# A change to a kernel

A Trainium2 kernel in Tile. Each change is traced through the code before it is run; then its result is given, and at the end why.

## The inputs

From the reference program:

~~~python
D_MODEL = 1024
BATCH = 1
SEQ = 1024
DEPTH = 1
D_PLE = 256
CONV_WIDTH = 4
NORM_EPS = 1e-6
RG_WIDTH = D_MODEL // 2
RG_BLOCKS = 8
RG_BLOCK = RG_WIDTH // RG_BLOCKS
RG_C = 8.0
GDN_HEADS = 8
GDN_DK = 128
GDN_DV = 128
GDN_KEY = GDN_HEADS * GDN_DK
GDN_VAL = GDN_HEADS * GDN_DV
GDN_CHUNK = 64
S5_WIDTH = D_MODEL // 2
S5_GROUP = 16
S5_GROUPS = S5_WIDTH // S5_GROUP
S5_STATE = 64
D_MIX = RG_WIDTH + GDN_VAL + S5_WIDTH
N_IN = 2 * RG_WIDTH + 2 * GDN_KEY + 2 * GDN_VAL + 2 * GDN_HEADS + 2 * S5_WIDTH
kernel_name = 'hymba_style_rglru_gdn_s5_hybrid'
_first_inputs = setup_inputs
_narrow_inputs = setup_inputs
~~~

The reference program's inputs, by name, type and shape:

~~~text
x: float32 [1, 1024, 1024]
p: float32 [1, 1, 1024, 256]
norm_g: float32 [1, 1024]
w_in: float32 [1, 1024, 6160]
rg_conv_w: float32 [1, 4, 512]
rg_conv_b: float32 [1, 512]
rg_w_a: float32 [1, 8, 64, 64]
rg_b_a: float32 [1, 512]
rg_w_x: float32 [1, 8, 64, 64]
rg_b_x: float32 [1, 512]
rg_lambda: float32 [1, 512]
gdn_conv_w: float32 [1, 4, 3072]
gdn_a_log: float32 [1, 8]
gdn_dt_bias: float32 [1, 8]
gdn_norm_g: float32 [1, 128]
s5_a_re: float32 [1, 32, 64]
s5_a_im: float32 [1, 32, 64]
s5_b_re: float32 [1, 32, 64, 16]
s5_b_im: float32 [1, 32, 64, 16]
s5_c_re: float32 [1, 32, 16, 64]
s5_c_im: float32 [1, 32, 16, 64]
s5_d: float32 [1, 512]
s5_log_dt: float32 [1, 32]
s5_w_glu: float32 [1, 512, 512]
s5_b_glu: float32 [1, 512]
w_out: float32 [1, 2048, 1024]
ple_norm_g: float32 [1, 1024]
ple_w_gate: float32 [1, 1024, 1024]
ple_w_proj: float32 [1, 256, 1024]
final_norm_g: float32 [1024]
~~~

## The kernel

This version passes the check below. Parts that the changes do not touch are left out, as marked.

~~~python
from contextlib import ExitStack
from inspect import isgenerator
import numpy as np
import concourse.bacc as bacc
import concourse.bass as bass
import concourse.tile as tile
from concourse import bass_utils, mybir
F32 = mybir.dt.float32
F32R = mybir.dt.float32r
AF = mybir.ActivationFunctionType
ALU = mybir.AluOpType
PSUM = bass.MemoryType.PSUM
DMA = "dma"
PE, ACT, DVE, POOL = (getattr(mybir.EngineType, n) for n in ("PE", "Activation", "DVE", "Pool"))
SP = mybir.EngineType.SP
DRAM = bass.MemoryType.DRAM
P = 128
S = 1024
D = 1024
KB = D // P
NT = S // P
EPS = 1e-6
HEADS = 8
SQRT_2PI = 0.7978845608028654
ORDER = [(z[0], int(z[1])) for z in "x0 s0 e0 g0 x1 s1 e1 g1 x2 s2 e2 g2 x3 s3 e3 g3".split()]
BASE, GATES, TAB = 1, 2, 2
SLOTS = dict(raw=2, cy=1, kT=4, dec=2, AT=3, qT=2, AQ=2, vn=2, sz=2, XT=2, kd=1, on=1, sA=1, sW=1)
class Task:
    def __init__(self, gen, lane, room, ready, prio, after):
        self.gen, self.lane, self.room, self.ready, self.prio, self.after, self.done = gen, lane, room, ready, prio, after, False
        self.name = gen.__name__
class Trunk:
    FILL = 1
    PINNED = (PE, DVE, ACT, POOL, SP)
    AHEAD = 0.5
    def __init__(self, tc, ins, out, dbg=None):
        self.tc, self.nc, self.i, self.out = tc, tc.nc, ins, out
        self.dbg_aps = dbg or {}
        self.tasks, self.count, self.last = [], 0, {}
        self.wts, self.wtask, self.est = {}, {}, {}
        self.queue, self.cold, self.late = {}, 3.4, 0.0
        self.seen, self.free, self.table, self.mem, self.tags = 0, {}, "", {}, {}
        self.open = {}
        self.hleft, self.drains, self.cybusy, self.rawbusy = [4, 4], [], [], []
    @property
    def now(self):
        return self.free.get(PE, 0.0)
    def pin(self, ins):
        prev = self.last.get(ins.engine)
        if prev is not None:
            self.tc.add_manual_dep(ins, prev, mybir.DependencyInfo(
                mybir.DependencyClass.NoSync, mybir.DependencyReason.DATA), reason="order")
        self.last[ins.engine] = ins.name
    def operand(self, x):
        a = x.bass_ap
        t, off = a.tensor, a.offset
        if a.space == DRAM:
            return t, (0, 1, off, off + 1 + sum((n - 1) * abs(s) for s, n in x.ap))
        row = 1
        for z in t.shape[1:]:
            row *= z
        p0, f0 = a.start_partition(), off % row
        return t, (p0, p0 + x.ap[0][1], f0, f0 + 1 + sum((n - 1) * abs(s) for s, n in x.ap[1:]))
    @staticmethod
    def lag(u, v):
        if u == v:
            return {PE: 0.0, ACT: 0.14, DVE: 0.127, POOL: 0.1, DMA: 0.91}[u]
        return 0.91 if u == DMA else 0.26 if v == PE else 0.2
# ... lines 69 to 82 left out
    def account(self):
        code = self.nc.cur_bb.bb.instructions
        last = 0.0
        for ins in code[self.seen:]:
# ... lines 87 to 96 left out
            for w, t, r in acc:
# ... lines 98 to 111 left out
                for (u, ww, a0, a1, b0, b1), end in m.items():
                    if (w != ww or w and a1 > 1) and a0 < p1 and p0 < a1 and b0 < f1 and f0 < b1:
                        ready = max(ready, end + self.lag(u, unit))
            n = 1
# ... lines 116 to 141 left out
    def mm(self, **kw):
        self.nc.tensor.matmul(**kw)
    def tr(self, **kw):
        self.nc.tensor.transpose(**kw)
    def fill(self, **kw):
        self.mm(**kw)
        self.count += 1
        if self.count % self.FILL == 0:
            self.tick()
    def ps(self, pool, shape, reads=1):
        t = pool.tile(shape, F32, name=self.names[pool])
        self.open[t.name] = [pool, reads]
        return t
    def room(self, pool, n=1):
        return sum(p is pool for p, _ in self.open.values()) + n <= self.bufs[pool]
    def spawn(self, gen, lane, prio=1, after=(), room=None):
        t = Task(gen, lane, room, self.account(), prio, tuple(after))
        self.tasks.append(t)
        self.tasks.sort(key=lambda z: z.prio)
        return t
    def step(self, t):
# ... lines 163 to 166 left out
        t.after = ()
        try:
            y = next(t.gen)
            if isinstance(y, tuple):
                t.lane, t.room = y
            else:
                t.lane, t.room = y or t.lane, None
        except StopIteration:
            t.done = True
# ... lines 176 to 178 left out
    def when(self, t):
        if not all(a.done for a in t.after):
            return None
        if t.room is not None and not (t.room() if callable(t.room) else self.room(t.room)):
            return None
        ready = max([t.ready] + [a.ready for a in t.after])
        e = {"v": DVE, "a": ACT, "g": POOL}.get(t.lane)
        return ready if e is None else max(ready, self.free.get(e, 0.0) - self.AHEAD)
# ... lines 187 to 200 left out
    def wait(self, cond):
        while not cond():
            self.tick()
            if not cond():
                self.free[PE] = max(self.now, min(z for z in map(self.when, self.tasks) if z is not None))
    def need(self, *tasks):
        self.wait(lambda: all(t.done for t in tasks))
    def slot(self, tag, shape, name, dtype=F32):
        return self.wk.tile(shape, dtype, name=name, tag=tag, bufs=SLOTS[tag])
    def consts(self, pool):
        nc = self.nc
        c = pool.tile([P, P], F32, name="ident")
# ... lines 213 to 216 left out
        c = pool.tile([P, P], F32, name="ones")
        nc.gpsimd.memset(c, 1.0)
        self.ones = c
        c = pool.tile([P, P], F32, name="upper")
# ... lines 221 to 223 left out
    def load(self, pool, name, shape, src=None):
        t = pool.tile(shape, F32, name="c_" + name)
        self.nc.sync.dma_start(out=t, in_=self.i[name] if src is None else src)
        return t
    def rsqrt(self, pool, x, n, tag):
        v = self.nc.vector
        y = pool.tile([P, n], F32, name=tag + "y", bufs=2)
        t = pool.tile([P, n], F32, name=tag + "t", bufs=2)
        I = mybir.dt.int32
        v.tensor_scalar(out=y.bitcast(I), in0=x.bitcast(I), scalar1=1, scalar2=None, op0=ALU.logical_shift_right)
        v.tensor_scalar(out=y.bitcast(I), in0=y.bitcast(I), scalar1=-1, scalar2=0x5f3759df, op0=ALU.mult, op1=ALU.add)
        for _ in range(3):
            v.scalar_tensor_tensor(out=t, in0=y, scalar=-0.5, in1=y, op0=ALU.mult, op1=ALU.mult)
            v.tensor_tensor(out=t, in0=t, in1=x, op=ALU.mult)
            v.scalar_tensor_tensor(out=y, in0=t, scalar=1.5, in1=y, op0=ALU.add, op1=ALU.mult)
        return y
    def rstd_of(self, pool, ss, scale, eps, n, tag):
        x = pool.tile([P, n], F32, name=tag, bufs=2)
        self.nc.vector.tensor_scalar(out=x, in0=ss, scalar1=scale, scalar2=eps, op0=ALU.mult, op1=ALU.add)
        return self.rsqrt(pool, x, n, tag)
    def transpose4(self, src, q, pt):
        for k in range(4):
            t = 4 * q + k
            self.tr(out=pt[:, k, :], in_=src[:, t * P:(t + 1) * P], identity=self.ident)
    def transpose_split(self, src, hi, lo, pool):
        nc = self.nc
        for q in range(2):
            yield "pe", pool
            pt = self.ps(pool, [P, 4, P], 2)
            self.transpose4(src, q, pt)
            yield "a"
            ts = slice(4 * q, 4 * q + 4)
            nc.scalar.copy(out=hi[:, ts], in_=pt)
            yield "v"
            nc.vector.tensor_tensor(out=lo[:, ts], in0=pt, in1=hi[:, ts].bitcast(F32), op=ALU.subtract)
    def norm_x(self, hpool, sp, startup):
        nc = self.nc
        self.hhi = hpool.tile([P, KB, S], F32R, name="hhi")
        self.hlo = hpool.tile([P, KB, S], F32R, name="hlo")
        gb = self.slot("kd", [P, D], "gb")
        next(startup)
        xt, there = [], []
        for t, tag in enumerate(("dec", "dec", "AT", "AT", "raw", "raw", "qT", "qT")):
            xt.append(self.slot(tag, [P, D], "xt"))
            self.account()
# ... lines 269 to 272 left out
            if t in (1, 3):
                next(startup)
        def turn(x, t):
            tl = slice(t * P, (t + 1) * P)
            yield from self.transpose_split(x, self.hhi[:, :, tl], self.hlo[:, :, tl], self.psg)
            self.hleft[t // 4] -= 1
        def rows(t0, n):
            ss = sp.tile([P, n], F32, name=f"xss{t0}")
# ... lines 281 to 286 left out
            for t in range(n):
# ... lines 288 to 293 left out
                else:
                    yield "v"
                    nc.vector.scalar_tensor_tensor(out=x, in0=x, scalar=r[:, t:t + 1], in1=gb, op0=ALU.mult, op1=ALU.mult)
                self.spawn(turn(x, t0 + t), "pe", 0, room=self.psg)
        self.account()
        for t0, n in ((0, 2), (2, 2), (4, 4)):
            self.spawn(rows(t0, n), "a", 0, room=lambda t0=t0: there[t0] <= self.now)
    def weight(self, key):
        nc = self.nc
        src, kb = (self.i["s5_w_glu"][key[1]], 4) if isinstance(key, tuple) else (self.i["w_blk"][key], KB)
        raw = self.wp.tile([P, kb, P], F32, name="wraw", bufs=1)
        nc.sync.dma_start(out=raw, in_=src)
        yield "a"
        hi = self.wp.tile([P, kb, P], F32R, name="whi")
        lo = self.wp.tile([P, kb, P], F32R, name="wlo")
        nc.scalar.copy(out=hi, in_=raw)
        yield "g"
        nc.gpsimd.tensor_tensor(out=lo, in0=raw, in1=hi.bitcast(F32), op=ALU.subtract)
        self.wts[key] = hi, lo
    def fetch(self, key):
        self.wtask[key] = self.spawn(self.weight(key), "d", 0)
    def take(self, key):
        self.need(self.wtask[key])
        if key in self.follow:
            self.fetch(self.follow[key])
        return self.wts.pop(key)
    def drain(self, ps, evac, half):
        r = evac(ps, half, slice(512 * half, 512 * half + 512))
        if isgenerator(r):
            yield from r
    def psum(self):
        self.need(*self.drains[-2:-1])
        return self.psp.tile([P, 512], F32, name="pp")
    def project(self, blk, evac, room=None, then=None):
        whi, wlo = self.take(blk)
        for half in range(2):
# ... lines 330 to 333 left out
            for k in range(KB):
                for w, h in ((whi, self.hhi), (whi, self.hlo), (wlo, self.hhi)):
                    self.fill(out=ps, lhsT=w[:, k, :], rhs=h[:, k, sl], start=(n == 0), stop=(n == 3 * KB - 1))
                    n += 1
            self.drains.append(self.spawn(self.drain(ps, evac, half), "a", -1, self.drains[-1:], room))
            if then:
                then(half)
    def project_conv(self, blk, wconv, bias, act=None):
# ... lines 342 to 347 left out
        def conv(half):
            sl = slice(512 * half, 512 * half + 512)
            for j in (2, 1, 0):
                nc.vector.scalar_tensor_tensor(out=y[:, sl], in0=raw[:, j + sl.start:j + sl.stop], scalar=wconv[:, j:j + 1],
                                               in1=y[:, sl], op0=ALU.mult, op1=ALU.add)
                yield
            if act:
                yield "a"
                yield from act(y, raw, sl)
        def evac(ps, half, sl):
            if half == 0:
                nc.gpsimd.memset(raw[:, :3], 0.0)
            nc.scalar.copy(out=raw[:, 3 + 512 * half:3 + 512 * half + 512], in_=ps)
            yield
            if bias is None:
                nc.scalar.activation(out=y[:, sl], in_=ps, func=AF.Identity, scale=wconv[:, 3:4])
            else:
                nc.scalar.activation(out=y[:, sl], in_=ps, func=AF.Identity, scale=wconv[:, 3:4], bias=bias)
# ... lines 366 to 369 left out
    def gates(self, pool, keep):
        nc = self.nc
        v = nc.vector
        raw = pool.tile([P, KB, 16], F32, name="baraw")
# ... lines 374 to 386 left out
        for half in range(2):
            sl = slice(512 * half, 512 * half + 512)
            yield "pe", lambda: not self.hleft[half] and self.room(self.psa)
            ps = self.ps(self.psa, [32, 512])
            for k in range(KB):
# ... lines 392 to 402 left out
        b2 = pool.tile([P, NT, 32], F32, name="b2")
        v.tensor_copy(out=b2, in_=ps)
        ba = pool.tile([P, NT, 16], F32, name="ba")
        v.tensor_tensor(out=ba, in0=b2[:, :, 0:16], in1=b2[:, :, 16:32], op=ALU.add)
        NZ = 68
        z = pool.tile([P, NZ], F32, name="spz")
# ... lines 409 to 412 left out
        na = pool.tile([P, NZ], F32, name="spna")
        v.scalar_tensor_tensor(out=na, in0=z, scalar=-1.0, in1=z, op0=ALU.mult, op1=ALU.min)
        yield "a"
        e = pool.tile([P, NZ], F32, name="spe")
        nc.scalar.activation(out=e, in_=na, func=AF.Exp)
        ea = pool.tile([P, 8], F32, name="ea")
        nc.scalar.activation(out=ea, in_=alog, func=AF.Exp)
        th = pool.tile([P, NT, 8], F32, name="bth")
        nc.scalar.activation(out=th, in_=ba[:, :, 0:8], func=AF.Tanh, scale=0.5)
        yield "v"
        d = pool.tile([P, NZ], F32, name="spd")
        v.tensor_scalar(out=d, in0=e, scalar1=2.0, scalar2=None, op0=ALU.add)
        v.reciprocal(out=d, in_=d)
        s = pool.tile([P, NZ], F32, name="sps")
        v.tensor_tensor(out=s, in0=e, in1=d, op=ALU.mult)
        s2 = pool.tile([P, NZ], F32, name="sps2")
        v.tensor_tensor(out=s2, in0=s, in1=s, op=ALU.mult)
        q = pool.tile([P, NZ], F32, name="spq")
# ... lines 431 to 437 left out
        sp = pool.tile([P, NZ], F32, name="sp")
        v.scalar_tensor_tensor(out=sp, in0=q, scalar=2.0, in1=z, op0=ALU.mult, op1=ALU.add)
        g = pool.tile([P, 8, NT], F32, name="gg")
        v.scalar_tensor_tensor(out=g, in0=sp[:, :64].rearrange("p (h t) -> p h t", h=8), scalar=-1.0,
                               in1=ea.unsqueeze(2).to_broadcast([P, 8, NT]), op0=ALU.mult, op1=ALU.mult)
        self.rsc = keep.tile([P, 4], F32, name="rsc")
        self.rsc2 = keep.tile([P, 4], F32, name="rsc2")
        v.tensor_scalar(out=self.rsc, in0=sp[:, 64:68], scalar1=4.0, scalar2=None, op0=ALU.mult)
        v.tensor_scalar(out=self.rsc2, in0=sp[:, 64:68], scalar1=-8.0, scalar2=None, op0=ALU.mult)
        self.beta = keep.tile([P, 64], F32, name="beta")
# ... lines 448 to 455 left out
        gc = keep.tile([P, 64], F32, name="gc")
        v.tensor_copy(out=gc, in_=ps[:, 0, :])
        df = pool.tile([P, 64], F32, name="gdf")
        v.tensor_tensor(out=df, in0=ps[:, 1, :], in1=gc, op=ALU.subtract)
        yield "a"
        self.egl = keep.tile([P, 64], F32, name="egl")
        nc.scalar.activation(out=self.egl, in_=ps[:, 1, :], func=AF.Exp)
        self.ekd = keep.tile([P, 64], F32, name="ekd")
        nc.scalar.activation(out=self.ekd, in_=df, func=AF.Exp)
        self.egc = keep.tile([P, 64], F32, name="egc")
# ... lines 466 to 470 left out
        self.negc = keep.tile([P, 64], F32, name="negc")
        v.tensor_scalar(out=self.negc, in0=self.egc, scalar1=-1.0, scalar2=None, op0=ALU.mult)
        gr = pool.tile([64, P], F32, name="gr")
        v.tensor_copy(out=gr, in_=pt)
        yield "d"
        self.grow = self.dram.tile([HEADS, S], F32, name="grow")
# ... lines 477 to 492 left out
    def rg_setup(self, cp):
# ... lines 494 to 498 left out
        def gates():
            self.rw = self.slot("XT", [P, 2, 4, P], "rw")
            nc.gpsimd.memset(self.rw, 0.0)
            yield "d"
            for n, nm in enumerate(("rg_w_a", "rg_w_x")):
                for b in range(2):
                    bs = slice(64 * b, 64 * b + 64)
                    nc.sync.dma_start(out=self.rw[bs, n, :, bs], in_=self.i[nm][:, b].rearrange("t i j -> i t j"))
        return self.spawn(gates(), "g", 2)
    def rg_tile(self, i, after):
        xr, raw, cv = self.project_conv(i, self.rcw[:, i, :], self.rcb[:, i:i + 1])
        box = []
        t = self.spawn(self.rg_post(i, xr, raw, box), "pe", after=cv + after, room=self.psa)
        self.cybusy = [t]
        self.rawbusy[-1] = lambda: t.done
        return t, box
    def rg_gate(self, i, box):
        sg = self.slot("sz", [P, S], "rsg")
        self.project(4 + i, lambda ps, half, sl: self.nc.scalar.activation(out=sg[:, sl], in_=ps, func=AF.Silu))
        box.extend((self.drains[-1], sg))
    def rg_post(self, i, xr, raw, box):
# ... lines 520 to 522 left out
        H = [slice(0, 512), slice(512, 1024)]
# ... lines 524 to 534 left out
        T = self.slot("sz", [P, S], "rT")
# ... lines 536 to 560 left out
    def exp_acc(self, T, x):
# ... lines 562 to 583 left out
        return ex, q, e2
    def cmul(self, eng, outr, outi, ar, ai, br, bi, t1, t2):
        m, tt = ALU.mult, eng.tensor_tensor
        tt(out=t1, in0=ai, in1=bi, op=m)
        tt(out=t2, in0=ai, in1=br, op=m)
        tt(out=outr, in0=ar, in1=br, op=m)
        tt(out=outr, in0=outr, in1=t1, op=ALU.subtract)
        tt(out=outi, in0=ar, in1=bi, op=m)
        tt(out=outi, in0=outi, in1=t2, op=ALU.add)
    def s5_base(self, keep, pool):
# ... lines 594 to 596 left out
        are = self.load(pool, "s5_a_re", sh)
# ... lines 598 to 600 left out
        small = self.wp.tile([P, 32, 32], F32, name="whi")
        free = iter(range(32))
        T = lambda n: small[:, next(free), :]
        wide = self.wp.tile([P, 32, 26], F32, name="wlo")
        yield "v"
        dt, _, _ = yield from self.exp_acc(T, ldt)
        yield
        ar, b = T("s_ar"), T("s_b")
        v.tensor_tensor(out=ar, in0=are, in1=dt, op=m)
        v.tensor_tensor(out=b, in0=aim, in1=dt, op=m)
        er, q, e2 = yield from self.exp_acc(T, ar)
        yield
        em = T("s_em")
# ... lines 614 to 644 left out
        kr = keep.tile(sh, F32, name="s_kr")
        ki = keep.tile(sh, F32, name="s_ki")
# ... lines 647 to 664 left out
        K = lambda n, w: keep.tile(sh + [w], F32, name=n)
        Aq, Bq, Ag, Bg = K("s_Aq", 8), K("s_Bq", 8), K("s_Ag", 9), K("s_Bg", 9)
        H0, H1 = slice(0, 64), slice(64, 128)
        ng = lambda o, i_: v.tensor_scalar(out=o, in0=i_, scalar1=-1.0, scalar2=None, op0=m)
        cpy = lambda o, i_: v.tensor_copy(out=o, in_=i_)
        for j in range(8):
            l = 7 - j
            cpy(Aq[H0, :, j], pr[H0, :, l])
            cpy(Aq[H1, :, j], pi[H1, :, l])
            ng(Bq[H0, :, j], pi[H0, :, l])
            cpy(Bq[H1, :, j], pr[H1, :, l])
            if j % 2:
                yield
# ... lines 678 to 680 left out
        ng(Bg[H1], pr[H1])
        self.s5p = (Aq, Bq, Ag, Bg)
        c8, s8 = keep.tile(sh, F32, name="s_c8"), keep.tile(sh, F32, name="s_s8")
        R8 = keep.tile(sh, F32, name="s_R8")
        cpy(c8, cs)
        cpy(s8, sn)
        cpy(R8, er)
        for _ in range(3):
            v.tensor_tensor(out=t1, in0=s8, in1=s8, op=m)
            v.scalar_tensor_tensor(out=s8, in0=s8, scalar=2.0, in1=c8, op0=m, op1=m)
            v.tensor_tensor(out=c8, in0=c8, in1=c8, op=m)
            v.tensor_tensor(out=c8, in0=c8, in1=t1, op=ALU.subtract)
            v.tensor_tensor(out=R8, in0=R8, in1=R8, op=m)
            yield
        ng(s8[H1], s8[H1])
        self.s5r = (c8, s8, R8)
    def s5_tables(self, i, pool, tabs):
        nc = self.nc
        g, v = nc.gpsimd, nc.vector
        m = ALU.mult
        gs = slice(8 * i, 8 * i + 8)
        bre, bim, cre, cim = (self.load(pool, n, [P, 8, 16], self.i[n][:, gs, :]) for n in
                              ("s5_b_re", "s5_b_im", "s5_c_re", "s5_c_im"))
        yield "v"
        sh = [P, 8, 16]
        br, bi = (pool.tile(sh, F32, name=n) for n in ("s_br", "s_bi"))
        Q = self.slot("AT", [P, 8, 8, 16], "s_Q")
        t = self.slot("AT", [P, 8, 8, 16], "s_tmp")
        G = self.slot("kT", [P, 8, 8, 16], "s_G")
        kr, ki = (a[:, gs].unsqueeze(2).to_broadcast(sh) for a in self.s5k)
        Aq, Bq, Ag, Bg = (a[:, gs, :] for a in self.s5p)
        G0 = pool.tile([P, 8, 16], F32, name="s_G0")
        def outer(o, tt, a, x, b, y, n, eng):
            s4 = [P, 8, n, 16]
            xa = lambda z: z.unsqueeze(2).to_broadcast(s4)
            aa = lambda z: z.unsqueeze(3).to_broadcast(s4)
            eng.tensor_tensor(out=o, in0=xa(x), in1=aa(a), op=m)
            yield
            eng.tensor_tensor(out=tt, in0=xa(y), in1=aa(b), op=m)
            yield
            eng.tensor_tensor(out=o, in0=o, in1=tt, op=ALU.add)
            yield
        def part_g():
            u = self.slot("AT", [P, 8, 8, 16], "s_tmg")
            yield from outer(G, u, Ag[:, :, 1:9], cre, Bg[:, :, 1:9], cim, 8, g)
            yield from outer(G0.unsqueeze(2), u[:, :, 0:1, :], Ag[:, :, 0:1], cre, Bg[:, :, 0:1], cim, 1, g)
        part = self.spawn(part_g(), "g", room=lambda: i == 0 or i - 1 in self.shifted)
        self.cmul(v, br, bi, bre, bim, kr, ki, t[:, :, 0, :], t[:, :, 1, :])
        yield
        yield from outer(Q, t, Aq, br, Bq, bi, 8, v)
        QT = self.slot("kT", [P, 8, P], "s_QT")
        Qf = Q.rearrange("p g j c -> p g (j c)")
        Gf = G.rearrange("p g l o -> p g (l o)")
        for q in range(2):
            pool_ = (self.psc, self.pso)[q]
            yield "pe", pool_
            pt = self.ps(pool_, [P, 4, P])
            for k in range(4):
                self.tr(out=pt[:, k, :], in_=Qf[:, 4 * q + k, :], identity=self.ident)
            yield "a"
            nc.scalar.copy(out=QT[:, 4 * q:4 * q + 4, :], in_=pt)
        yield "v"
        C, Sn = self.slot("qT", [P, 8, P], "s_C"), self.slot("AQ", [P, 8, P], "s_S")
        c8, s8, R8 = self.s5r
        v.tensor_copy(out=C[:, :, 0], in_=c8[:, gs])
        v.tensor_copy(out=Sn[:, :, 0], in_=s8[:, gs])
        n = 1
        uw = t.rearrange("p g l o -> p (g l o)")
        u, w = (uw[:, 512 * z:512 * z + 512].rearrange("p (g k) -> p g k", g=8) for z in range(2))
        while n < P:
            bc = lambda a: a[:, :, n - 1:n].to_broadcast([P, 8, n])
            self.cmul(v, C[:, :, n:2 * n], Sn[:, :, n:2 * n], C[:, :, :n], Sn[:, :, :n], bc(C), bc(Sn), u[:, :, :n], w[:, :, :n])
            n *= 2
            yield
        Kp = self.slot("AT", [16, 8, P], "s_Kp")
        for q in range(2):
            pool_ = (self.psc, self.pso)[q]
            yield "pe", lambda: part.done and part.ready <= self.now and self.room(pool_)
            pt = self.ps(pool_, [16, 4, P])
            for k in range(4):
                gg = 4 * q + k
                self.mm(out=pt[:, k, 0:16], lhsT=Qf[:, gg, 112:128], rhs=G0[:, gg, :], start=True, stop=True)
                self.mm(out=pt[:, k, 16:128], lhsT=Qf[:, gg, 112:128], rhs=Gf[:, gg, 0:112], start=True, stop=True)
            yield "a"
            nc.scalar.copy(out=Kp[:, 4 * q:4 * q + 4, :], in_=pt)
        tabs.extend((QT, Kp, Gf, C, Sn, R8[:, gs]))
    def swap(self, dst, src):
        self.nc.sync.dma_start(out=dst[0:64], in_=src[64:128])
        self.nc.sync.dma_start(out=dst[64:128], in_=src[0:64])
    def s5_in(self, i, tables, tabs, box, outs):
        sh = [P, 8, P]
        uP = self.slot("vn", sh, "s_uP")
        self.project(40 + i, lambda ps, half, sl: self.nc.scalar.copy(
            out=uP[:, :, 64 * half:64 * half + 64], in_=ps.rearrange("p (c j) -> p j c", j=8)))
        t = self.spawn(self.s5_post(i, uP, tabs), "d", 0, tables + self.drains[-1:])
        outs.append(self.spawn(self.s5_out(i, uP, box), "d", 1, outs[-1:] + [t], lambda: len(box) > 0))
        return t
    def s5_gate(self, i):
        nc = self.nc
        self.wait(lambda: all(z() for z in self.rawbusy[-2:-1]))
        sg = self.slot("raw", [P, 8, P], "s_sg")
        self.project(44 + i, lambda ps, half, sl: nc.scalar.activation(
            out=sg[:, :, 64 * half:64 * half + 64], in_=ps.rearrange("p (c j) -> p j c", j=8), func=AF.Silu))
        def save():
            nc.sync.dma_start(out=self.sgd[i], in_=sg.rearrange("p j c -> p (j c)"))
            yield
        sv = self.spawn(save(), "d", 1, self.drains[-1:])
        self.rawbusy.append(lambda: sv.done)
    def s5_post(self, i, uP, tabs):
        nc = self.nc
        v = nc.vector
        m = ALU.mult
        sh = [P, 8, P]
        QT, Kp, Gf, C, Sn, R8 = tabs
        nc.sync.dma_start(out=self.ud[i], in_=uP)
        yield "d"
        U = self.slot("kd", sh, "s_U")
        src = self.ud[i].rearrange("(g c) j k -> j c g k", c=16)
        for j in range(8):
            nc.sync.dma_start(out=U[16 * j:16 * j + 16], in_=src[j])
        MT = self.slot("XT", [P, 8, P], "s_MT")
        def shift():
            nc.gpsimd.memset(MT, 0.0)
            yield "d"
            for j in range(8):
                nc.sync.dma_start(out=MT[16 * j:16 * j + 16, :, 16 * j:P], in_=Kp[:, :, 0:P - 16 * j])
                if j == 3:
                    yield
            self.shifted.add(i)
        shifted = self.spawn(shift(), "g", 1)
        V = self.slot("on", sh, "s_V")
        t1 = self.slot("sA", sh, "s_V1")
# ... lines 813 to 831 left out
        Z = self.slot("on", sh, "s_Z")
# ... lines 833 to 841 left out
        X = self.slot("sA", sh, "s_X")
# ... lines 843 to 848 left out
        Y = self.slot("sW", sh, "s_Y")
        for q in range(2):
            yield "pe", lambda: shifted.done and self.room(self.psg)
            pt = self.ps(self.psg, [P, 4, P])
            for k in range(4):
# ... lines 854 to 862 left out
    def s5_out(self, i, uP, box):
        nc = self.nc
        f = lambda a: a.rearrange("p g k -> p (g k)")
        Yc = box[0].tile([P, 8, P], F32, name="s_Yc", bufs=1)
        nc.sync.dma_start(out=Yc, in_=self.yd[i])
        yield "v"
        nc.vector.scalar_tensor_tensor(out=f(Yc), in0=f(uP), scalar=self.s5d[:, i:i + 1], in1=f(Yc), op0=ALU.mult, op1=ALU.add)
        yield "a"
        nc.scalar.activation(out=Yc, in_=Yc, func=AF.Gelu_apprx_tanh)
        yield "d"
        nc.sync.dma_start(out=self.zd[i], in_=f(Yc))
    def gdn_setup(self, cp):
        self.gcw = self.load(cp, "gdn_conv_w", [P, 24, 4])
        self.gng = self.load(cp, "gdn_norm_g", [P, 1])
        nc = self.nc
        self.adiag = self.dram.tile([HEADS, 4, NT, 32, 32], F32, name="adiag")
        self.xdiag = self.dram.tile([HEADS, 4, NT, 32, 32], F32, name="xdiag")
        self.decs = 0
        self.hd = [dict() for _ in range(HEADS)]
    def load_dec(self, h):
        yield "d", lambda: self.decs < SLOTS["dec"]
        self.decs += 1
        dec = self.slot("dec", [P, NT, P], "dec")
        self.nc.sync.dma_start(out=dec, in_=self.dec[h].rearrange("p (t i) -> p t i", t=NT))
        return dec
    def k_proj(self, h):
        nc, d = self.nc, self.hd[h]
        kT = d["kT"] = self.slot("kT", [P, S], "kT")
        def act(y, raw, sl):
            nc.scalar.activation(out=kT[:, sl], in_=y[:, sl], func=AF.Silu)
            yield
        y, raw, cv = self.project_conv(16 + h, self.gcw[:, 8 + h, :], None, act)
        d["k"] = self.spawn(self.k_post(h, cv), "d", after=cv[:1] + [self.decays[h]] + ([self.hd[h - 3]["levels"]] if h >= 3 else []))
    def sums(self, src, cv):
        nc = self.nc
        ss = self.tiny.tile([P, NT], F32, name="ss", bufs=2)
        for q in range(2):
            yield "pe", lambda: cv[q].done and cv[q].ready <= self.now and self.room(self.psg)
            pt = self.ps(self.psg, [P, 4, P], 4)
            self.transpose4(src, q, pt)
            yield "a"
            for k in range(4):
                nc.scalar.activation(out=pt[:, k, :], in_=pt[:, k, :], func=AF.Square, accum_out=ss[:, 4 * q + k:4 * q + k + 1])
        yield "v"
        return ss
    def products(self, a, b, q):
        yield "pe", self.psg
        pt = self.ps(self.psg, [P, 4, P])
        for k in range(4):
            sl = slice((4 * q + k) * P, (4 * q + k + 1) * P)
            self.mm(out=pt[:, k, :], lhsT=a[:, sl], rhs=b[:, sl], start=True, stop=True)
        return pt
    def k_post(self, h, cv):
        nc, d = self.nc, self.hd[h]
        kT = d["kT"]
        hs = slice(h * NT, (h + 1) * NT)
        dec = yield from self.load_dec(h)
        ps = yield from self.sums(kT, cv)
        ss = self.tiny.tile([P, NT], F32, name="kss", bufs=2)
        nc.vector.tensor_scalar(out=ss, in0=ps, scalar1=EPS, scalar2=None, op0=ALU.add)
        r = self.rsqrt(self.tiny, ss, NT, "kr")
        bp = d["bp"] = self.tiny.tile([P, NT], F32, name="bp", bufs=5)
        nc.vector.tensor_tensor(out=bp, in0=r, in1=r, op=ALU.mult)
        nc.vector.tensor_tensor(out=bp, in0=bp, in1=self.beta[:, hs], op=ALU.mult)
        sk = d["sk"] = self.tiny.tile([P, NT], F32, name="sk", bufs=5)
        nc.vector.tensor_tensor(out=sk, in0=ss, in1=r, op=ALU.mult)
        AT = d["AT"] = self.slot("AT", [P, NT, P], "AT")
        for q in range(2):
            pt = yield from self.products(kT, kT, q)
            self.open[pt.name][1] = 4
            yield "v"
            for k in range(4):
                t = 4 * q + k
                nc.vector.scalar_tensor_tensor(out=AT[:, t, :], in0=pt[:, k, :], scalar=bp[:, t:t + 1],
                                               in1=dec[:, t, :], op0=ALU.mult, op1=ALU.mult)
                if k == 1:
# ... lines 939 to 941 left out
        for b in range(4):
            bs = slice(32 * b, 32 * b + 32)
            nc.sync.dma_start(out=self.adiag[h, b].rearrange("t j i -> j t i"), in_=AT[bs, :, bs])
    def solve(self, h0):
        nc = self.nc
        A = self.slot("sA", [64, 32, 32], "sA")
        nc.sync.dma_start(out=A, in_=self.adiag[h0:h0 + 2].rearrange("h b t j i -> (h b t) j i"))
        W = self.slot("sW", [64, 32, 32], "sW")
# ... lines 950 to 953 left out
        tmp = self.gp.tile([64, 256], F32, name="sT", bufs=1)
# ... lines 955 to 965 left out
    def q_proj(self, h):
        nc, d = self.nc, self.hd[h]
        qT = d["qT"] = self.slot("qT", [P, S], "qT")
        def act(y, raw, sl):
            nc.scalar.activation(out=qT[:, sl], in_=y[:, sl], func=AF.Silu)
            yield
        y, raw, cv = self.project_conv(8 + h, self.gcw[:, h, :], None, act)
        d["q"] = self.spawn(self.q_post(h, cv), "d", after=cv[:1] + [d["k"]])
    def q_post(self, h, cv):
        nc, d = self.nc, self.hd[h]
        dec = yield from self.load_dec(h)
        ps = yield from self.sums(d["qT"], cv)
        cq = d["cq"] = self.tiny.tile([P, NT], F32, name="cq", bufs=3)
        nc.vector.tensor_scalar(out=cq, in0=ps, scalar1=EPS, scalar2=EPS * 128.0, op0=ALU.add, op1=ALU.mult)
        AQ = d["AQ"] = self.slot("AQ", [P, NT, P], "AQ")
        for q in range(2):
            pt = yield from self.products(d["kT"], d["qT"], q)
            yield "v"
            nc.vector.tensor_tensor(out=AQ[:, 4 * q:4 * q + 4, :], in0=pt, in1=dec[:, 4 * q:4 * q + 4, :], op=ALU.mult)
        self.decs -= 1
    def v_proj(self, h):
        nc, d = self.nc, self.hd[h]
        def act(y, raw, sl):
            nc.scalar.activation(out=y[:, sl], in_=y[:, sl], func=AF.Silu)
            yield
        y, raw, cv = self.project_conv(24 + h, self.gcw[:, 16 + h, :], None, act)
        d["v"] = self.spawn(self.v_post(h, y), "pe", after=cv + [d["k"]], room=self.psg)
        self.cybusy = [d["v"]]
    def v_post(self, h, y):
        nc, d = self.nc, self.hd[h]
        vn = d["vn"] = self.slot("vn", [P, NT, P], "vn")
        for q in range(2):
            pt = self.ps(self.psg, [P, 4, P])
            self.transpose4(y, q, pt)
            yield "v"
            ts = slice(4 * q, 4 * q + 4)
            nc.vector.tensor_tensor(out=vn[:, ts, :], in0=pt, in1=d["sk"][:, ts].unsqueeze(2).to_broadcast([P, 4, P]),
                                    op=ALU.mult)
            if q == 0:
                yield "pe", self.psg
    def z_proj(self, h):
        nc, d = self.nc, self.hd[h]
        sz = d["sz"] = self.slot("sz", [P, S], "sz")
        self.project(32 + h, lambda ps, half, sl: nc.scalar.activation(out=sz[:, sl], in_=ps, func=AF.Silu))
        d["z"] = self.drains[-1]
    def levels(self, h):
        nc, gp, d = self.nc, self.gp, self.hd[h]
        a = nc.scalar
        AT = d["AT"]
        XT = d["XT"] = self.slot("XT", [P, NT, P], "XT")
        nc.gpsimd.memset(XT, 0.0)
        yield "d"
        for b in range(4):
            bs = slice(32 * b, 32 * b + 32)
            nc.sync.dma_start(out=XT[bs, :, bs], in_=self.xdiag[h, b].rearrange("t c i -> c t i"))
        yield "g"
        X = gp.tile([P, NT, 64], F32, name="Xs", bufs=1)
        nc.gpsimd.memset(X[0:32, :, 32:64], 0.0)
        yield "v"
        for b, c in ((0, 0), (1, 32), (2, 0)):
            bs = slice(32 * b, 32 * b + 32)
            nc.vector.transpose(out=X[bs, :, c:c + 32], in_=XT[bs, :, bs])
        yield "pe", self.psa
        ps = self.ps(self.psa, [P, NT, 32], 2)
        for t in range(NT):
            for b in (0, 64):
                self.mm(out=ps[b + 32:b + 64, t, :], lhsT=AT[b:b + 32, t, b + 32:b + 64],
                        rhs=X[b:b + 32, t, 0:32], start=True, stop=True)
        yield "a"
        M = gp.tile([P, NT, 32], F32, name="M1", tag="M", bufs=1)
# ... lines 1036 to 1039 left out
        for t in range(NT):
            self.mm(out=ps[32:64, t, :], lhsT=XT[32:64, t, 32:64], rhs=M[32:64, t, :], start=True, stop=True)
            for b in (0, 64):
                self.mm(out=ps[b:b + 32, t, :], lhsT=M[b + 32:b + 64, t, :],
                        rhs=XT[b + 32:b + 64, t, b + 32:b + 64], start=True, stop=True)
        yield "a"
        a.mul(out=X[32:64, :, 0:32], in_=ps[32:64], mul=-1.0)
        for b in (0, 64):
            a.mul(out=XT[b:b + 32, :, b + 32:b + 64], in_=ps[b:b + 32], mul=-1.0)
        yield "pe", self.psa
        ps = self.ps(self.psa, [P, NT, 64])
        for t in range(NT):
            self.mm(out=ps[64:128, t, :], lhsT=AT[0:64, t, 64:128], rhs=X[0:64, t, :], start=True, stop=True)
        yield "a"
        M = gp.tile([P, NT, 64], F32, name="M2", tag="M", bufs=1)
# ... lines 1055 to 1057 left out
        for t in range(NT):
            self.mm(out=ps[0:64, t, :], lhsT=M[64:128, t, :], rhs=XT[64:128, t, 64:128], start=True, stop=True)
        yield "a"
        a.mul(out=XT[0:64, :, 64:128], in_=ps[0:64], mul=-1.0)
    def chain(self, h):
        nc, gp, d = self.nc, self.gp, self.hd[h]
        v, a = nc.vector, nc.scalar
        kT, qT, AQ, XT, vn, bp = (d[k] for k in ("kT", "qT", "AQ", "XT", "vn", "bp"))
        on = d["on"] = self.slot("on" if h % 2 else "kd", [P, NT, P], "on")
        so = d["so"] = gp.tile([P, NT], F32, name="so", bufs=2)
        Sm = None
        for t in range(NT):
            hc = h * NT + t
            sl = slice(t * P, (t + 1) * P)
            R = vn[:, 0, :]
# ... lines 1073 to 1081 left out
            if t:
                yield "v"
                R = gp.tile([P, P], F32, name="R", bufs=2)
                v.scalar_tensor_tensor(out=R, in0=p1, scalar=self.negc[:, hc:hc + 1], in1=vn[:, t, :],
                                       op0=ALU.mult, op1=ALU.add)
                oi = gp.tile([P, P], F32, name="oi", bufs=2)
                a.activation(out=oi, in_=po[:, 1, :], func=AF.Copy, scale=self.egc[:, hc:hc + 1])
            if t < NT - 1:
                kd = gp.tile([P, P], F32, name="kd", bufs=2)
                a.activation(out=kd, in_=pk, func=AF.Copy, scale=self.ekd[:, hc:hc + 1])
            yield "pe", self.psc
            p2 = self.ps(self.psc, [P, P])
            self.mm(out=p2, lhsT=XT[:, t, :], rhs=R, start=True, stop=True)
            yield "v"
            V = gp.tile([P, P], F32, name="V", bufs=2)
# ... lines 1097 to 1103 left out
            if t < NT - 1:
                So, Sm = Sm, gp.tile([P, P], F32, name="Sm", bufs=2)
# ... lines 1106 to 1110 left out
            self.spawn(self.chain_out(h, t, po, oi if t else None), "v", 0)
            yield "pe", lambda: self.room(self.psc) and self.room(self.pso) and self.room(self.psa)
    def chain_out(self, h, t, po, oi):
        nc, gp, d = self.nc, self.gp, self.hd[h]
        on = d["on"]
        if t == 0:
            nc.vector.tensor_copy(out=on[:, 0, :], in_=po[:, 0, :])
        else:
            nc.vector.tensor_tensor(out=on[:, t, :], in0=oi, in1=po[:, 0, :], op=ALU.add)
        yield "a"
        sq = gp.tile([P, P], F32, name="osq", bufs=1)
        nc.scalar.activation(out=sq, in_=on[:, t, :], func=AF.Square, accum_out=d["so"][:, t:t + 1])
        d["out"] = t
    def finish(self, h):
        nc, gp, d = self.nc, self.gp, self.hd[h]
        v = nc.vector
        on, so, sz = d["on"], d["so"], d["sz"]
        r = gp.tile([P, NT], F32, name="orr", bufs=2)
        yield "v", lambda: d["out"] == NT - 1
        v.scalar_tensor_tensor(out=r, in0=so, scalar=1.0 / 128, in1=d["cq"], op0=ALU.mult, op1=ALU.add)
        r = self.rsqrt(gp, r, NT, "or")
        szv = sz.rearrange("p (t i) -> p t i", t=NT)
        for q in range(2):
# ... lines 1134 to 1145 left out
    def gdn(self, zs):
        hd = self.hd
        for h in range(HEADS):
            d = hd[h]
            prev = [hd[h - 1]["chain"]] if h else []
            d["chain"] = self.spawn(self.chain(h), "pe", 0, [d["levels"], d["q"], d["v"]] + prev,
                                    lambda: self.room(self.psc) and self.room(self.pso) and self.room(self.psa))
            d["fin"] = self.spawn(self.finish(h), "v", 1, [d["chain"], d["z"]])
            if h + 3 < HEADS:
# ... lines 1155 to 1169 left out
    def mm3(self, ps, pairs):
        n, last = 0, 3 * len(pairs) - 1
        for (ah, al), (bh, bl) in pairs:
            for l, r in ((ah, bh), (ah, bl), (al, bh)):
                self.fill(out=ps, lhsT=l, rhs=r, start=(n == 0), stop=(n == last))
                n += 1
    def glu_prep(self, zs):
        nc = self.nc
        for k, (ta, tb) in enumerate((("kT", "kT"), ("sA", "sW"), ("vn", "XT"), ("qT", "AQ"))):
            yield "d", lambda: self.decs < SLOTS["dec"] and (self.hd[7]["solve"], self.hd[6]["chain"])[k > 1].done
            self.decs += 1
# ... lines 1181 to 1191 left out
        def pre(i, box):
            z = self.slot("cy", [P, S], "gz")
            nc.sync.dma_start(out=z, in_=self.zd[i])
            g = self.slot("sz", [P, S], "gg")
            nc.sync.dma_start(out=g, in_=self.sgd[i])
            yield "g"
            nc.gpsimd.tensor_tensor(out=g, in0=g, in1=z, op=ALU.mult)
            box.append(g)
        def post(i, sig, box):
            nc.vector.tensor_tensor(out=sig, in0=sig, in1=box[0].rearrange("p (j c) -> p c j", c=P), op=ALU.mult)
            yield "d"
            nc.sync.dma_start(out=self.mix[12 + i], in_=sig.rearrange("p c j -> p (c j)"))
# ... lines 1204 to 1221 left out
    def ple_proj(self):
        nc = self.nc
        self.ppd = self.dram.tile([S, D], F32, name="ppd")
        H = [slice(0, 512), slice(512, 1024)]
        raws, hl = {}, {}
        tags = iter((("vn", "vn"), ("XT", "XT"), ("sz", "sz"), ("on", "sA")))
        src = ("pT", "ple_w_proj")
        for n in range(2):
            for k in range(2):
                raws[n, k] = self.slot("kT", [P, S], "praw")
                a, b = next(tags)
                hl[n, k] = self.slot(a, [P, S], "ph", F32R), self.slot(b, [P, S], "pl", F32R)
        def part(half, n, k):
            r, (hi, lo) = raws[n, k][:, H[half]], (z[:, H[half]] for z in hl[n, k])
            nc.scalar.copy(out=hi, in_=r)
            e, lane = (nc.gpsimd, "g") if half else (nc.vector, "v")
            yield lane
            e.tensor_tensor(out=lo, in0=r, in1=hi.bitcast(F32), op=ALU.subtract)
        parts = {}
        for half, n in ((0, 0), (0, 1), (1, 1), (1, 0)):
            for k in range(2):
                nc.sync.dma_start(out=raws[n, k][:, H[half]], in_=self.i[src[n]][k * P:(k + 1) * P, H[half]])
                parts[half, n, k] = self.spawn(part(half, n, k), "a", 0)
            if (half, n) != (0, 0):
                yield
        def save(ps, t, nh, o):
            nc.scalar.copy(out=o[:, H[nh]], in_=ps)
            if nh:
                yield "g"
                nc.gpsimd.dma_start(out=self.ppd[t * P:(t + 1) * P, :], in_=o)
            yield
        yield
        for t in range(NT):
            tl = slice(t * P, (t + 1) * P)
            o = self.slot("AQ", [P, D], "po")
            for nh in range(2):
                self.need(*(parts[z, n, k] for k in range(2) for z, n in ((t // 4, 0), (nh, 1))))
                if nh:
                    self.wait(lambda: self.room(self.psa))
                    ps = self.ps(self.psa, [P, 512])
                else:
                    self.need(*self.drains[-4:-3])
                    ps = self.psp.tile([P, 512], F32, name="pp")
# ... lines 1265 to 1267 left out
    def wstream(self):
        nc = self.nc
        items = [("o", nh, k) for nh in range(2) for k in self.korder] + [("g", n2, k) for n2 in range(2) for k in range(KB)]
        for n, key in enumerate(items):
            yield "d", lambda: self.wused + 16 > n and n < len(self.ws) + 2
            w = self.i["w_out" if key[0] == "o" else "ple_w_gate"]
            raw = self.slot("raw", [P, 512], "wsr")
            nc.sync.dma_start(out=raw, in_=w[key[2] * P:(key[2] + 1) * P, 512 * key[1]:512 * key[1] + 512])
            hl = self.fr.tile([P, 2, 512], F32R, name="ws", bufs=16)
            self.spawn(self.split_late(raw, hl, key, self.ws, nc.gpsimd), "a", 1)
    def split_late(self, raw, hl, key, store, e):
        nc = self.nc
        nc.scalar.copy(out=hl[:, 0, :], in_=raw)
        yield "v" if e is nc.vector else "g"
        e.tensor_tensor(out=hl[:, 1, :], in0=raw, in1=hl[:, 0, :].bitcast(F32), op=ALU.subtract)
        store[key] = hl
    def mstream(self):
        nc = self.nc
        n = 0
        for nh in range(2):
            for g in range(2):
                for k in self.korder:
                    yield "d", lambda: self.mused + 3 > n and n < len(self.ms) + 2 and (k != 4 + HEADS - 1 or self.hd[HEADS - 1]["fin"].done)
                    raw = self.slot("dec", [P, 512], "mr")
                    nc.sync.dma_start(out=raw, in_=self.mix[k, :, 512 * g:512 * g + 512])
                    m = self.slot("AT", [P, 2, 512], "mhl", F32R)
                    self.spawn(self.split_late(raw, m, (nh, g, k), self.ms, nc.vector), "a", 0)
                    n += 1
    def until(self, store, key):
        self.wait(lambda: key in store)
        return store[key]
    def out_proj(self):
        nc = self.nc
        self.h = [self.slot(t, [P, D], "h") for t in ("qT", "qT", "AQ", "AQ", "vn", "vn", "XT", "XT")]
        sets = [[(self.psp, "pp")] * 2 + [(self.psg, "pg")] * 2,
                [(self.psa, "pg")] * 2 + [(self.psc, "pc"), (self.pso, "po")]]
        def add(tt, sl, ps, nh):
            xt = self.slot("cy", [P, 512], "fx")
            nc.sync.dma_start(out=xt, in_=self.i["x"][tt * P:(tt + 1) * P, sl])
            yield "v"
            nc.vector.tensor_tensor(out=self.h[tt][:, sl], in0=ps, in1=xt, op=ALU.add)
            if nh == 1 and tt == 0:
                self.ple_gains()
            if nh == 1 and tt == 3:
                for z in range(2):
                    self.spawn_norm(z)
                    self.spawn_transpose(z)
        n, adds = 0, []
        for nh in range(2):
            sl = slice(512 * nh, 512 * nh + 512)
            for g in range(2):
                if n >= 2:
                    self.need(*adds[4 * n - 8:4 * n - 4])
                ps = [pool.tile([P, 512], F32, name=nm) for pool, nm in sets[n % 2]]
# ... lines 1322 to 1334 left out
    def spawn_norm(self, t):
        self.norms[t] = self.spawn(self.ple_norm(t), "a", 0)
    def spawn_transpose(self, t):
        self.spawn(self.ple_transpose(t), "pe", 0, [self.norms[t]])
    def ple_norm(self, t):
        nc, sp = self.nc, self.tiny
        ht = self.h[t]
        hs = self.hs[t] = self.slot("sz", [P, D], "fhs")
        ss = sp.tile([P, 1], F32, name="fss", bufs=2)
        nc.scalar.activation(out=hs, in_=ht, func=AF.Square, accum_out=ss)
        yield "v"
        r = self.rstd_of(sp, ss, 1.0 / D, EPS, 1, "fr")
        yield
        nc.vector.scalar_tensor_tensor(out=hs, in0=ht, scalar=r, in1=self.plg, op0=ALU.mult, op1=ALU.mult)
    def ple_transpose(self, t):
        ta, tb = ("kT", "kT") if t % 2 else ("sA", "sW")
        th = self.slot(ta, [P, KB, P], "fth", F32R)
        tlo = self.slot(tb, [P, KB, P], "ftl", F32R)
        yield from self.transpose_split(self.hs[t], th, tlo, self.psg)
        self.hT[t] = (th, tlo)
    def stream_setup(self):
        self.ws, self.ms, self.wused, self.mused = {}, {}, 0, 0
        self.norms, self.hT, self.hs = {}, {}, {}
        self.korder = list(range(3 + HEADS)) + [12, 13, 14, 15, 3 + HEADS]
    def ple_gains(self):
        nc = self.nc
        self.plg = self.slot("kT", [P, D], "plg")
        nc.sync.dma_start(out=self.plg, in_=self.i["ple_norm_g"].partition_broadcast(P))
        self.fng = self.slot("kT", [P, D], "fng")
        nc.sync.dma_start(out=self.fng, in_=self.i["final_norm_g"].partition_broadcast(P))
    def ple(self, sp):
        nc = self.nc
        def fetch(t, box):
            pp = self.slot("dec", [P, D], "fpp")
            nc.sync.dma_start(out=pp, in_=self.ppd[t * P:(t + 1) * P, :])
            box.append(pp)
            yield
        def gated(t, gt, box, sl):
            e, lane = (nc.vector, "v") if t == NT - 1 else (nc.gpsimd, "g")
            yield lane
            e.tensor_tensor(out=gt[:, sl], in0=gt[:, sl], in1=box[0][0][:, sl], op=ALU.mult)
            yield
            e.tensor_tensor(out=self.h[t][:, sl], in0=self.h[t][:, sl], in1=gt[:, sl], op=ALU.add)
            yield "a"
            nc.scalar.activation(out=gt[:, sl], in_=self.h[t][:, sl], func=AF.Square,
                                 accum_out=box[1][:, sl.start // 512:sl.start // 512 + 1])
        def post(t, ss2):
            ht = self.h[t]
            r2 = sp.tile([P, 1], F32, name="fs2", bufs=2)
            nc.vector.tensor_tensor(out=r2, in0=ss2[:, 0:1], in1=ss2[:, 1:2], op=ALU.add)
            r2 = self.rstd_of(sp, r2, 1.0 / D, EPS, 1, "fr2")
            yield
            for sl in ([slice(0, D)] if t < NT - 1 else [slice(0, 512), slice(512, D)]):
                nc.vector.scalar_tensor_tensor(out=ht[:, sl], in0=ht[:, sl], scalar=r2[:, 0:1], in1=self.fng[:, sl],
                                               op0=ALU.mult, op1=ALU.mult)
                yield "d"
                nc.sync.dma_start(out=self.out[t * P:(t + 1) * P, sl], in_=ht[:, sl])
                yield "v"
        posts = []
        for t in range(NT):
# ... lines 1395 to 1403 left out
            ss2, parts = sp.tile([P, 2], F32, name="fss2", bufs=2), []
# ... lines 1405 to 1416 left out
    def build(self):
        tc, nc = self.tc, self.nc
        with ExitStack() as st:
            E = st.enter_context
            self.stack = st
            self.dram = E(tc.tile_pool(name="dram", bufs=1, space=DRAM))
            self.mix = self.dram.tile([16, P, S], F32, name="mix")
            cp = E(tc.tile_pool(name="const", bufs=1))
            self.tiny = cp
            self.wk = E(tc.tile_pool(name="wk", bufs=1))
            self.consts(cp)
            self.psp = E(tc.tile_pool(name="psp", bufs=2, space=PSUM))
            self.psg = E(tc.tile_pool(name="psg", bufs=2, space=PSUM))
            self.psa = E(tc.tile_pool(name="psa", bufs=2, space=PSUM))
            self.psc = E(tc.tile_pool(name="psc", bufs=1, space=PSUM))
            self.pso = E(tc.tile_pool(name="pso", bufs=1, space=PSUM))
            hst = ExitStack()
            self.wp = E(tc.tile_pool(name="wp", bufs=2, side="right"))
            hp = hst.enter_context(tc.tile_pool(name="hn", bufs=1, side="right"))
# ... lines 1436 to 1442 left out
            self.ud = self.dram.tile([4, P, 8, P], F32, name="ud")
            self.yd = self.dram.tile([4, P, 8, P], F32, name="yd")
            self.zd = self.dram.tile([4, P, S], F32, name="zd")
            self.sgd = self.dram.tile([4, P, S], F32, name="sgd")
            self.dec = self.dram.tile([HEADS, P, S], F32, name="dec")
            with ExitStack() as s5s:
                s5k = s5s.enter_context(tc.tile_pool(name="s5k", bufs=1))
                p1 = s5s.enter_context(tc.tile_pool(name="p1s", bufs=1))
                sbs = ExitStack()
                sb = sbs.enter_context(tc.tile_pool(name="s0", bufs=1))
# ... lines 1453 to 1467 left out
                for kind, i in ORDER:
# ... lines 1469 to 1479 left out
                    else:
                        self.need(*last)
                        self.rg_gate(i, gate)
                        if i == 0:
                            self.need(g, base)
                            sbs.close()
                            box.append(s5s.enter_context(tc.tile_pool(name="s5y", bufs=1)))
# ... lines 1487 to 1493 left out
            with tc.tile_pool(name="gdn", bufs=1) as self.gp:
# ... lines 1495 to 1504 left out
                self.fr = st.enter_context(tc.tile_pool(name="fr", bufs=1, side="right"))
# ... lines 1506 to 1546 left out
_NC = None
def program(shapes):
    nc = bacc.Bacc("TRN2", target_bir_lowering=False, num_devices=1)
    ins = {n: nc.dram_tensor("in_" + n, s, F32, kind="ExternalInput").ap() for n, s in shapes.items()}
    out = nc.dram_tensor("out_y", (S, D), F32, kind="ExternalOutput").ap()
    with tile.TileContext(nc) as tc:
        Trunk(tc, ins, out).build()
    nc.compile()
    return nc
def kernel(**inputs):
    a = layout(**inputs)
    nc = program({k: v.shape for k, v in a.items()})
    r = bass_utils.run_bass_kernel_spmd(nc, [{"in_" + k: v for k, v in a.items()}], core_ids=[0])
    return r.results[0]["out_y"].reshape(1, S, D)
~~~

## The check

Each version is built for the chip and then run in the instruction-level simulator with its race detector on. The run must end, and the outputs must be finite and agree with the reference within bounds. A version can fail by a data race, a semaphore race, a deadlock, NaN or inf, wrong values, a read of memory that it has not written, or a refusal by the build. The simulator fills memory that was never written with NaN and refuses most reads of bytes that still belong to an earlier tile. Tile gives a tile its slot at its first write; tiles of one tag take their slots in the order in which the code first writes them, while other ready work may be reordered; a deadlock over slots is found when the kernel is built.

## Change 1, to the kernel above

~~~diff
--- before.py
+++ after.py
@@ -752,7 +752,7 @@
             self.cmul(v, C[:, :, n:2 * n], Sn[:, :, n:2 * n], C[:, :, :n], Sn[:, :, :n], bc(C), bc(Sn), u[:, :, :n], w[:, :, :n])
             n *= 2
             yield
-        Kp = self.slot("AT", [16, 8, P], "s_Kp")
+        Kp = self.slot("XT", [16, 8, P], "s_Kp")
         for q in range(2):
             pool_ = (self.psc, self.pso)[q]
             yield "pe", lambda: part.done and part.ready <= self.now and self.room(pool_)
~~~

### Trace

1. The diff has one hunk. In `s5_tables`, `Kp = self.slot("AT", [16, 8, P], "s_Kp")` becomes `self.slot("XT", ...)`. The shape, dtype and instructions stay. Tag "AT" (3 slots) loses one tile per trip i = 0..3, and tag "XT" (2 slots) gains one.

2. Legality and size of the new place. `Kp` is [16, 8, 128] fp32, so 4096 bytes per partition. The other XT tiles have 4096 bytes each, among them `rw` [P, 2, 4, P] with 2·4·128·4 = 4096 bytes, and `s_MT` [P, 8, P] with 4096 bytes. The slot size does not grow and the start partition stays 0. `nc.scalar.copy(out=Kp[:, 4 * q:4 * q + 4, :], in_=pt)` still reads PSUM and writes SBUF, which the Trainium skill's PSUM page allows ScalarE. This closes without a fault.

3. Old tag. Per trip "AT" held `s_Q`, `s_tmp`, `s_tmg` and `s_Kp`. One tile fewer lets later AT tiles start no later. `Kp` needs no bytes of an AT neighbour, because both copies together write all 8 groups and 128 columns. This closes.

4. Who else writes tag "XT" in this phase? Printed users are `self.rw = self.slot("XT", [P, 2, 4, P], "rw")` in `rg_setup` and `MT = self.slot("XT", [P, 8, P], "s_MT")` in `s5_post`; `ple_proj` takes the pair `("XT", "XT")` at the start, and later `levels` takes one per head. Before the change the S5 and RG phase needed `rw` in one slot while MT(0), MT(1), MT(2), MT(3) rotated through the other.

5. How long does each live? `rw` is allocated once, filled by `memset` and by DMAs `out=self.rw[bs, n, :, bs]`, whose third dimension holds all four tiles t = 0..3. The reads of `rw` sit in left-out lines of `rg_post`. The printed shape and the single fill show that the blocks for tile 3 must last until `rg_post(3)`, spawned by x3, the thirteenth entry of `ORDER`.

6. `Kp` lives from the first scalar copy to its last reader in `shift`: `nc.sync.dma_start(out=MT[16 * j:16 * j + 16, :, 16 * j:P], in_=Kp[:, :, 0:P - 16 * j])`, j = 0..7. Trip j = 0 moves 128 columns, j = 4 moves 64, j = 7 moves 16. Each writes `MT`, after `nc.gpsimd.memset(MT, 0.0)`. So `MT` is first written while `Kp` still has all eight reads ahead.

7. Count for i = 0 if `rw` is written first. `rw` takes XT slot 0 and Kp(0) takes slot 1. The memset of MT(0) needs a slot. Can Kp(0) give one up? Its release needs the eight DMAs, which overwrite what the memset wrote and so follow it. Can `rw` give one up? Its release needs the gate reads up to tile 3, traced after s0. Neither is free.

8. Could `rg_post(3)` run ahead of the blocked memset? `pin` chains instructions on PE, DVE, ACT, POOL and SP in traced order. The Y matmuls of `s5_post` wait in trace order on `shifted.done` and are emitted on PE after it; the GpSimd memset blocks every later pinned Pool instruction, and the blocked SP copies hold later SP weight loads such as `raw` in `weight`. x3's projection needs those weights. So the path to the last `rw` read passes behind the memset.

9. Could the other first-write order escape? Suppose Kp(0) and MT(0) precede `rw`. `rw` would then follow Kp(0)'s release. The gate load is likely traced by then, but `self.need(g, base)` in e0 does not show it, since the line binding `g` is left out. For i = 1, `part_g` waits on `i - 1 in self.shifted`, then Kp(1) takes MT(0)'s slot once that is read, and MT(1) again finds `rw` and Kp(1) in both slots. The cycle of step 7 repeats at s1, still before x3. With order Kp, rw, MT it appears at i = 0.

10. Would the trace-time gates prevent it? `room` counts PSUM tiles only and `decs` counts `dec` tiles. Nothing printed throttles XT, and `shift` is spawned on lane "g" without a room, so its memset is emitted regardless of slot state. The question stays open as a fault.

11. Weighing. No operand, bound or value is wrong, and Tile would order any slot reuse, so a race or stale read is not the first symptom. Three tiles with overlapping lives, `rw`, `Kp` and `MT`, contend for two slots, and the release of `Kp` waits on the tile that wants its slot. The left-out reads of `rw` are the only unseen piece, and its four-tile shape supports the long life. The forecast is a slot deadlock, found when the kernel is built.

Verdict before the run: it deadlocks (chance of passing: 4 in 100).

### Result

The version deadlocked.

~~~text
DeadlockException: Deadlock detected!
Tile s_MT_1103 (needed by I-1111, InstMemset from kernel.py::803) is waiting for a slot of tag 'XT' of pool 'wk' (bufs=2); all of that tag's slots are held by rw_762, s_Kp_1046.
If the tiles on a line above must be live at the same time, raise bufs= for their tag or give some of them another tag.
  line 1558, in kernel: nc = program({k: v.shape for k, v in a.items()})
  line 1552, in program: with tile.TileContext(nc) as tc:
~~~

## Trying a fix

Step 7 found this fault: `rw_762` and `s_Kp_1046` hold both slots of tag 'XT' (bufs=2), while the memset I-1111 of `s_MT_1103` waits. `s_MT` needs a slot elsewhere; "vn" has equal 4096-byte tiles, provided that `s5_out(i - 1)` has released its `uP`.

~~~diff
--- before.py
+++ after.py
@@ -773,5 +773,5 @@
         self.project(40 + i, lambda ps, half, sl: self.nc.scalar.copy(
             out=uP[:, :, 64 * half:64 * half + 64], in_=ps.rearrange("p (c j) -> p j c", j=8)))
-        t = self.spawn(self.s5_post(i, uP, tabs), "d", 0, tables + self.drains[-1:])
+        t = self.spawn(self.s5_post(i, uP, tabs), "d", 0, tables + self.drains[-1:] + outs[-1:])
         outs.append(self.spawn(self.s5_out(i, uP, box), "d", 1, outs[-1:] + [t], lambda: len(box) > 0))
         return t
@@ -799,5 +799,5 @@
         for j in range(8):
             nc.sync.dma_start(out=U[16 * j:16 * j + 16], in_=src[j])
-        MT = self.slot("XT", [P, 8, P], "s_MT")
+        MT = self.slot("vn", [P, 8, P], "s_MT")
         def shift():
             nc.gpsimd.memset(MT, 0.0)
~~~

`XT` keeps `rw` and one `Kp` at a time; `part_g` already holds the next `Kp` behind the previous shift. In `vn`, `uP(i)` and `MT(i)` fill both slots, and the new dependency traces the last read of `uP(i - 1)` first. Slot sizes stay. The risks are a left-out `vn` user in `rg_post` and `uP(i)` written before the Y matmuls of the previous trip are traced. Three projections between the trips make the second unlikely. Chance of passing: 72 in 100.

The patched version deadlocked.

~~~text
DeadlockException: Deadlock detected!
Tile s_uP_1842 (needed by I-1920, InstTensorCopy from kernel.py::773) is waiting for a slot of tag 'vn' of pool 'wk' (bufs=2); all of that tag's slots are held by s_MT_1609, s_uP_1365.
Tile pg_1950 (needed by I-1951, InstMatmult from kernel.py::143) is waiting for a slot of tag 'pg' (without tag= or offset=, a tile's tag is its name) of pool 'psa' (bufs=2); all of that tag's slots are held by pg_1916, pg_1926.
If the tiles on a line above must be live at the same time, raise bufs= for their tag or give some of them another tag.
  line 1558, in kernel: nc = program({k: v.shape for k, v in a.items()})
  line 1552, in program: with tile.TileContext(nc) as tc:
~~~

### A second try, on top of the first

The first fault is gone: no tile waits for 'XT'. The first patch fell short on "vn" and brought a new cycle there. `s_uP_1842`, an evacuation copy (I-1920), finds both slots held by `s_MT_1609` and `s_uP_1365`, likely the previous trip's pair. `s_uP_1365` needs `s5_out` and `s_MT_1609` needs the Y matmuls of `s5_post`, both of them traced work of one trip. The patch made only the new `s5_post` wait for `outs[-1:]`, but the scalar copy into `uP` comes earlier, in the drains of `self.project`. That blocked ACT copy holds later pinned ACT work, so the `pg_1950` matmul starves behind `pg_1916` and `pg_1926`. A repair must trace the previous `s5_post` and `s5_out` to their ends before the new `uP` is written. `outs[-1]` follows both, so one `need` at the head of `s5_in` suffices.

~~~diff
--- before.py
+++ after.py
@@ -770,4 +770,5 @@
     def s5_in(self, i, tables, tabs, box, outs):
         sh = [P, 8, P]
+        self.need(*outs[-1:])
         uP = self.slot("vn", sh, "s_uP")
         self.project(40 + i, lambda ps, half, sl: self.nc.scalar.copy(
~~~

With `need`, every reader of the old `uP` and `MT` is traced before the next evacuation, so neither slot's release can sit behind that copy. At i = 0 `outs` is empty, and from i = 1 on `box` has been filled by e0. The wait ticks other tasks and shifts their trace order; a tighter tag in left-out `rg_post` lines, or a left-out `vn` user, could surface. Space totals stay unchanged. Chance of passing: 77 in 100.

The patched version passed the check.

The run confirms that the two patches together cure the build's deadlock and keep `Kp` in "XT"; the patched version was not run on a chip. `need` adds more order than needed: it traces the previous `s5_out` to its end before `s5_in` starts its projection. The try's "must" is too strict: by the printed code, tracing the previous `s5_post` first would let `MT` release one slot, enough for the new `uP`, while `outs[-1:]` guards the new `MT`; this was not tested. `need` also makes the added `outs[-1:]` redundant as a dependency. The first try ran `outs[-1:]` without `need` and deadlocked; `need` was not tested without `outs[-1:]`. Gating the drains through `room` is another place, also untested. The message does not show where the releasing work stood in the trace: part of it was likely traced only after the blocked copy. The pinned ACT chain rests on left-out calls.

## Why change 1 failed

The rule that decides comes from the message and the code: tiles of one tag that must be live together may not outnumber its slots. Before the change, "XT" served one `MT` at a time beside the long-lived weights, and `Kp` in "AT" waited only for scratch whose uses end without that trip's `Kp` or `MT`.

The second deadlock adds a rule: a tile's first write must not stand in a pinned queue ahead of work that has to release its slot. Originally "vn" held only `uP` in this phase, as far as printed and apart from the pair that `ple_proj` takes at the start, so the previous trip's tile could stay live while the next was written.

On a chip. The build stops while the instructions are being ordered, so no program exists and nothing reaches a chip.

The trace in hindsight. The forecast was right, by the real cause; step 7 decided it, with step 6 supplying the dependency of `Kp`'s release on `MT`.

Step 10 overstates: "Nothing printed throttles XT". For i above 0, `room=lambda: i == 0 or i - 1 in self.shifted` delays `part`, and the matmuls for `Kp` wait on `part.done`. That gate orders `Kp` of a trip after the previous shift, as step 9 itself used, but does not keep a trip's own `Kp` and `MT` apart.

Steps 5 and 8 rested partly on left-out reads of `rw` and call sites of `pin`. The first message settles that `rw` was still held; step 9's alternative orders were not run. Step 11 is wrong to call the left-out reads of `rw` "the only unseen piece": the call sites of `pin` and the line that binds `g` are left out too.

The patched version leaves `rw` and `Kp` together in "XT" and passes with `MT` elsewhere, which agrees with step 11's count of three tiles for two slots.

To carry over. When a tile moves to another tag, count the tiles of that tag that must be live together, including long-lived ones filled once, and check whether the moved tile's last read writes a tile that still needs a slot of the same tag. Make the same count for the tag that a repair moves a tile into, across neighbouring trips.
